# A change to a kernel

A Trainium2 kernel in Tile. Each change is traced through the code before it is run; then its result is given, and at the end why.

## The inputs

From the reference program:

~~~python
D_MODEL = 1024
BATCH = 1
SEQ = 1024
DEPTH = 2
CHUNK = 64
Q_BLOCK = 128
A_WIDTH = D_MODEL // 2
CONV_WIDTH = 31
B_WIDTH = D_MODEL // 2
LRU_BLOCKS = 8
LRU_BLOCK_DIM = B_WIDTH // LRU_BLOCKS
LRU_CONV_WIDTH = 4
LRU_C = 8.0
IN_WIDTH = 2 * A_WIDTH + 2 * B_WIDTH
DIFF_HEADS = D_MODEL // 128
DIFF_HEAD_DIM = 64
DIFF_V_DIM = 2 * DIFF_HEAD_DIM
QK_WIDTH = DIFF_HEADS * 2 * DIFF_HEAD_DIM
V_WIDTH = DIFF_HEADS * DIFF_V_DIM
ROPE_THETA = 10000.0
D_FF = ((8 * D_MODEL // 3 + 255) // 256) * 256
LN_EPS = 1e-5
DN_ALPHA = (2 * DEPTH) ** 0.25
DN_BETA = (8 * DEPTH) ** -0.25
N_EVEN = (DEPTH + 1) // 2
N_ODD = DEPTH // 2
NEG_INF = -1e30
DEPTH_2 = 1
N_MLSTM_HEADS = 4
MLSTM_WIDTH = D_MODEL // 2
V_HEAD_DIM = MLSTM_WIDTH // N_MLSTM_HEADS
QK_HEAD_DIM = V_HEAD_DIM // 2
QK_WIDTH_2 = N_MLSTM_HEADS * QK_HEAD_DIM
N_GATES = 4 * N_MLSTM_HEADS
CHUNK_2 = 128
N_FOURIER_GROUPS = 4
FOURIER_WIDTH = D_MODEL - MLSTM_WIDTH
FOURIER_GROUP_DIM = FOURIER_WIDTH // N_FOURIER_GROUPS
def setup_inputs(seed=0):
    out = dict(first_inputs(seed))
    for name, value in second_inputs(seed + 1).items():
        if name != "x":
            out[name + "_2"] = value
    return out
def setup_inputs(seed=0):
    import zlib
    import numpy as np
    out = dict(_drawn_inputs(seed))
    spreads = {}
    factors = {'even_cnorm_b': 3.012, 'even_b_a': 33.071, 'even_b_x': 8.0, 'odd_subln_g': 3.354}
    for name, (base, spread) in spreads.items():
        noise = np.random.default_rng([zlib.crc32(name.encode()), seed]).standard_normal(out[name].shape)
        drawn = base * np.exp(spread * noise) if base else spread * noise
        out[name] = __import__('jax').numpy.asarray(drawn.astype(out[name].dtype))
    for name, factor in factors.items():
        out[name] = (out[name] * factor).astype(out[name].dtype)
    return out
~~~

## The kernel

This version passes the check below. Parts that the changes do not touch are left out, as marked.

~~~python
# ... lines 1 to 5 stand in the diff
from concourse import mybir
from concourse.masks import make_identity
F32 = mybir.dt.float32
F32R = mybir.dt.float32r
BF16 = mybir.dt.bfloat16
AF = mybir.ActivationFunctionType
ALU = mybir.AluOpType
AX = mybir.AxisListType
P = 128
S = 1024
D = 1024
KT = D // P
NTT = S // P
H512 = 512
EPS = 1e-5
DN_ALPHA = 4.0 ** 0.25
ALPHA2 = 2.0 ** 0.25
LAMBDA_INIT = 0.8 - 0.6 * math.exp(-0.3)
NF1 = 2816 // P
NF2 = 4096 // P
NEG = -1.0e30
EARLY = (1, 1, 2, 2)
WD = {4: (0, 1, 1, 1, 1, 0, 0, 0), 6: (0, 1, 1, 1, 1, 1, 1, 0), 8: (1, 1, 1, 1, 1, 1, 1, 1)}
PARTS1 = ((8, "x"), (4, "u"), (4, "x"), (6, "u"))
PARTS2 = ((8, "x"), (6, "u"), (8, "x"), (6, "u"), (4, "x"))
L2 = 2
DV = 1
LEAD = 2
VU = ()
PK = 1
HM, HS, TQ, QO = 0, 2, 4, (0, 0, 0, 0, 0, 1, 1, 2)
LQ, QF = 5, (0, 0, 0, 0, 1, 1, 1, 1)
HT, HN, FT = (7,), (7,), 2
WS = 2
EV, AB = 1, 1
GC, GA = ((1,), (2, 3)), ((), (), (), ((0, 0),), ((1, 0), (0, 1)), ())
W0P, WOP, WQP, WVP = (), (), (), ()
ZU = 2
GR = ((8,), (9,), (10,), (4,), (5,), (6, 7, 11))
SG, SW, SH = 3, 9, 1
# ... lines 46 to 53 stand in the diff
NC1 = 0
EY = 2
W0 = 0
HA = 1
FF = (2, 2, 2, 2, 2, 2, 1, 1, 2, 1, 1, 2, 1, 1, 2, 1)
FW = (0, 0, 0, 0, 0, 0, 1, 1, 1, 1, 1, 1, 1, 1, 0, 0)
FE = (2, 2, 1, 1, 1, 0, 1, 0, 1, 0, 1, 0, 1, 0, 1, 1)
AF0, AS = 8, (0, 0, 0)
ME, MO = (0, 1, 2), (1, 0, 2)
NMV, N2 = 0, 1
LE, LO = 2, 2
LV, LF, TV, TF = 6, 4, 5, 3
COLS = {}
_n = 0
for _name, _w in (
    ("b_in", 16), ("conv_w", 124), ("conv_b", 4), ("cnorm_g", 4), ("cnorm_b", 4),
    ("lconv_w", 16), ("lconv_b", 4), ("b_a", 4), ("b_x", 4), ("lam", 4),
    ("subln_g", 1), ("b_ff1", 32), ("norm_w", 4), ("lqk", 4),
    ("b_ada", 32), ("mix_g0", 8), ("mix_b0", 8), ("ffn_g0", 8), ("ffn_b0", 8), ("mix_g1", 8),
    ("mix_b1", 8),
# ... lines 74 to 77 left out
ROWS = ["mix_g0", "mix_b0", "ffn_g0", "ffn_b0", "mix_g1", "mix_b1", "ffn_g1", "ffn_b1",
        "ln1_g", "ln1_b", "ln2_g", "ln2_b", "b_ff2", "b_gate", "c"] + [f"ada{m}" for m in range(6)]
# ... lines 80 to 83 left out
class Feat:
    def __init__(self, net):
        self.net, self.halves = net, [None, None]
    def __getitem__(self, h):
        if self.halves[h] is None:
            self.halves[h] = self.net.x16("xh"), self.net.x16("xl")
# ... lines 90 to 93 left out
class Blocks:
    def __init__(self, net):
        self.net, self.f, self.pairs, self.single = net, {}, {}, {}
    def pair(self, n):
        if n not in self.pairs:
            self.pairs[n] = self.net.x16("bh"), self.net.x16("bl")
        return self.pairs[n]
    def one(self, n):
        if n not in self.single:
            self.single[n] = [[self.net.u("bs", (P, 2, H512), F32R) for _ in range(2)] for _ in range(2)]
# ... lines 104 to 109 left out
    def put_one(self, n, j, src):
        hi, lo = self.one(n)
        for a in range(2):
            self.net.split(hi[a][:, :, blk(j)], lo[a][:, :, blk(j)], src[:, 2 * a:2 * a + 2, :])
    def put(self, i, f):
        self.f[i] = f
        if i < 4:
            hi, lo = self.pair("B")
            self.net.split(hi[:, :, blk(i)], lo[:, :, blk(i)], f)
        else:
            self.put_one("B22", i - 4, f[:, 4:8, :])
    def sums(self, i):
        j, v = i - 4, self.net.nc.vector
        r, l = self.f.pop(i), self.f.pop(j)
        ta, tb = (self.net.u("ts", (P, 2, 4, P)) for _ in range(2))
# ... lines 125 to 130 left out
        self.net.split(hi[:, :, blk(j)], lo[:, :, blk(j)], t8)
        self.put_one("T3", j, tb[:, 0])
        self.put_one("T4", j, tb[:, 1])
class Net:
    def __init__(self, ctx, tc, A):
# ... lines 136 to 139 left out
        self.cst = pool("cst", 1)
# ... lines 141 to 147 left out
        self.dram = pool("dr", 1, space=bass.MemoryType.DRAM)
        nc = self.nc
        self.ident = self.cst.tile([P, P], F32, name="ident")
        make_identity(nc, self.ident)
        self.col = self.cst.tile([P, NCOL], F32, name="col")
        nc.sync.dma_start(self.col, A["cols"])
        self.ones = self.cst.tile([P, P], F32, name="ones")
        nc.gpsimd.memset(self.ones, 1.0)
        self.mhalf = self.cst.tile([P, 8], F32, name="mhalf")
# ... lines 157 to 163 left out
    def u(self, name, shape=(P, D), dt=F32):
        return self.up.tile(list(shape), dt, tag="u", name=self.name(name))
    def x16(self, name, shape=(P, KT, H512), dt=F32R):
# ... lines 167 to 173 left out
    def pb(self, name):
        return self.psb.tile([P, D], F32, tag="b", name=self.name(name))
    def split(self, hi, lo, src, pool=False):
        self.nc.scalar.copy(hi, src)
        (self.nc.gpsimd if pool else self.nc.vector).tensor_sub(lo, src, hi.bitcast(F32))
    def raw(self, src, shape=(P, D)):
        r = self.rp.tile(list(shape), F32, tag="raw", name=self.name("raw"))
        self.nc.sync.dma_start(r, src)
        return r
    def wpair(self, r, shape=(P, D), up=False, pool=False):
# ... lines 184 to 190 left out
    def weight(self, src, shape=(P, KT, P), up=False, pool=False):
        return self.wpair(self.raw(src, shape), shape, up, pool)
# ... lines 193 to 197 left out
    def feat_steps(self, out, w, x, h):
        for k in range(KT):
            self.mm3(out, (w[0][:, k, :], w[1][:, k, :]),
                     (x[h][0][:, k, :], x[h][1][:, k, :]), k == 0, k == KT - 1)
            if k % 2:
                yield
# ... lines 204 to 206 left out
    def gb(self, g, b):
        t = []
        for n in (g, b):
            r = ROWS.index(n)
            t.append(self.u("gb"))
            self.nc.sync.dma_start(t[-1], self.A["rows"][r:r + 1, :].to_broadcast([P, D]))
# ... lines 213 to 217 left out
    def stats(self, t, n):
        nc = self.nc
        parts = (n + H512 - 1) // H512
        st = self.mp.tile([P, parts, 6], F32, tag=f"bn{parts}", name=self.name("st"), bufs=6)
        for j in range(parts):
# ... lines 223 to 231 left out
    def ln_stats(self, t):
        a = self.sums.pop(id(t), None)
        if a is None:
            mv, rs = self.stats(t, D)
# ... lines 236 to 238 left out
        nm, sq, rs = self.small("nm", 1), self.small("sq", 1), self.small("rs", 1)
        (nc.vector if NMV else nc.gpsimd).tensor_scalar(nm, a, -1.0 / D, None, op0=ALU.mult)
        junk = self.mp.tile([P, D], BF16, tag="t512", name=self.name("junk"), bufs=3)
        nc.scalar.activation(junk, t, AF.Square, bias=nm, accum_out=sq)
        self.rsqrt(rs, sq, 1.0 / D, EPS)
        self.moments[id(t)] = nm, rs, -1.0
    def ln_apply(self, t, gb=None, eng=None, out=None, acc=False, on_dve=False):
        nc = self.nc
        o = t if out is None else out
        mu, rs, sign = self.moments.pop(id(t))
        if gb is not None and eng is None:
# ... lines 250 to 252 left out
        elif on_dve:
            nc.vector.tensor_scalar(o, t, mu, rs, op0=ALU.subtract if sign > 0 else ALU.add, op1=ALU.mult)
        else:
            nm = self.small("nm", 1)
            nc.gpsimd.tensor_scalar(nm, mu, -sign, rs, op0=ALU.mult, op1=ALU.mult)
            nc.scalar.activation(o, t, AF.Identity, bias=nm, scale=rs)
            if gb is not None:
                eng[0].tensor_mul(o, o, gb[0])
                eng[1].tensor_add(o, o, gb[1])
    def pipe(self, stages, tiles=range(NTT)):
        n = len(tiles)
        for t in range(n + max(lag for lag, _ in stages)):
            for lag, f in stages:
                if 0 <= t - lag < n:
                    f(tiles[t - lag])
    def to_feat(self, t, i, x, g=None, b=None, nd=4, small=False):
        nc = self.nc
        if small:
            ps = [self.pa("tr") for _ in range(2)]
            pk = [ps[k // 4][:, blk(k % 4)] for k in range(KT)]
        else:
            p = self.pb("tr")
            pk = [p[:, blk(k)] for k in range(KT)]
        for k in range(KT):
            nc.tensor.transpose(pk[k], t[:, blk(k)], self.ident)
        if isinstance(x, Blocks):
            f = self.u("f", (P, KT, P))
            if g is None:
                for a in range(2):
                    src = ps[a] if small else p[:, half(a)]
                    nc.scalar.copy(f[:, 4 * a:4 * a + 4, :], src.rearrange("p (k t) -> p k t", k=4))
        elif g is not None:
            f = self.u("f", (P, KT, P))
        if g is not None:
            for k in range(KT):
# ... lines 288 to 293 left out
        elif not isinstance(x, Blocks):
# ... lines 295 to 300 left out
            f = p.rearrange("p (k t) -> p k t", k=KT)
# ... lines 302 to 306 left out
    def cols(self, name, n=KT):
        k = COLS[name]
        return self.col[:, k:k + n]
    def load_w_out(self, src, k0, pool=()):
        w = self.x16("woh", (P, 4, D)), self.x16("wol", (P, 4, D))
        for k in range(4):
            r = self.raw(src[:, k0 + k, :])
# ... lines 314 to 351 left out
    def mixer_even(self, xr, xn, start):
# ... lines 353 to 356 left out
        for h in range(2):
            r = self.rp.tile([P, KT, P], F32, tag="raw", name=self.name("raw"))
            w0.append([self.wp.tile([P, KT, P], F32R, tag="w", name=self.name("w0")) for _ in range(2)])
            for k in range(0, KT, 2):
# ... lines 361 to 381 left out
        ca = self.cst.tile([P, 8], F32, name="ca")
# ... lines 383 to 395 left out
        def a_proj(c):
# ... lines 397 to 402 left out
            if c > 0:
                proj(4 + c, gate)
                yield
                proj(c, val)
                return
            yield
# ... lines 409 to 452 left out
        def g_steps(cs):
            ws = [self.weight(A["w_in0"][8 + c], pool=8 + c in W0P) for c in cs]
            gs = [self.u("gel") for c in cs]
            for h in range(2):
                for c, w, g in zip(cs, ws, gs):
# ... lines 458 to 465 left out
                    yield
        def run(g):
            for _ in g:
                pass
        run(a_proj(0))
        conv(0, 0)
        for c in range(4):
# ... lines 473 to 478 left out
            run(g)
# ... lines 480 to 525 left out
        done = set()
        def once(f):
            def g(i):
                if (f, i) not in done:
                    done.add((f, i))
# ... lines 531 to 542 left out
        self.pipe(pre + [(2, prod_ab), (2, lambda i: prod_b(i + 4)), (3, norm)], range(4))
# ... lines 544 to 546 left out
        self.pipe(pre + [(0, lambda i: feat(i - 4)), (LE, prod_a), (LE + ME[0], more), (LE + ME[1], more),
                         (LE + ME[2], more), (LE + 1, norm), (LE + 2, feat), (LE + 3, more), (LE + 3, xn.sums)],
                  range(4, 8))
    def mixer_end(self, xr, xn, layer):
        def norm(i):
            self.ln_stats(xr[i])
            self.ln_apply(xr[i], on_dve=True)
            self.spill_x(layer, i, xr[i])
        def feat(i):
            self.to_feat(xr[i], i, xn, self.cols(f"mix_g{layer}"), self.cols(f"mix_b{layer}"), NDB[i], TSM)
# ... lines 557 to 564 left out
    def prepare(self, s0, s1, first=True, rest=True):
        nc, o = self.nc, {}
        shape = (P, KT, P)
# ... lines 568 to 600 left out
    def product(self, o, x, keep, finish, sum22, early):
        nc = self.nc
        if not early:
            px = self.corner(o, x, keep)
        py = self.pa("wy")
        self.term(py, o["S2"], x, "T2", True, True)
        nc.vector.tensor_add(py, py, keep)
        u2 = self.tmp("u2")
        nc.scalar.copy(u2, py)
        pz = self.pa("wz")
        self.term(pz, o["S1"], x, "T1", True, True)
        p5 = self.tmp("p5")
        nc.scalar.copy(p5, pz)
        nc.vector.tensor_add(pz, pz, u2)
        if not early:
            self.corner2(o, x, px, finish)
        self.term(py, o["S3"], x, "T3", False, True)
        sum22(py, p5)
        self.term(pz, o["S4"], x, "B22", False, True)
# ... lines 620 to 626 stand in the diff
        hd = [self.dram.tile([n, P, S], F32, name=self.name("hd")) for n, _ in parts]
        part_of = lambda f: max(j for j in range(len(parts)) if edges[j] <= f)
        ctx, kept = {}, {}
        def keep(q, m):
            n = q * nm + m
            if n // 2 not in kept:
                kept[n // 2] = self.u("keep", (P, 2, H512))
            return kept[n // 2][:, n % 2, :]
        def dst(q, i, h):
            c = ctx.setdefault(q, {})
            if i not in c:
                c[i] = self.u("g")
            return c[i][:, half(h)]
        def finisher(q, m):
            def finish(i, h, p):
                f, d = 2 * q + i, dst(q, i, h)
                done(m, f, d, p)
                if m == nm - 1:
                    j = part_of(f)
                    nc.sync.dma_start(hd[j][f - edges[j], :, half(h)], d)
# ... lines 647 to 654 left out
        order = [(q, m) for q in range(npair) for m in range(nm)]
        shares, begun, started = iter(EARLY), [], set()
# ... lines 657 to 659 left out
        def start():
            for _ in range(next(shares)):
                q, m = order[len(started)]
                started.add((q, m))
                o = self.prepare(src(2 * q, m), None, rest=False)
# ... lines 665 to 669 left out
        yield start
        def steps(n):
            if side is not None:
                for _ in range(n):
                    next(side, None)
        def prep(n):
            q, m = order[n]
            return self.prepare(src(2 * q, m), src(2 * q + 1, m), first=(q, m) not in started)
        def weights(j):
            n, kind = parts[j]
            out = ws[j] = []
            for f in range(edges[j], edges[j + 1]):
                r = down_weight(f)
                if kind == "u":
                    out.append(self.wpair(r, up=True))
                    yield
                    continue
                if (f - edges[j]) % 2 == 0:
                    t = self.x16("wd", (P, 4, D))
                e = 2 * ((f - edges[j]) % 2)
                self.split(t[:, e, :], t[:, e + 1, :], r)
                out.append((t[:, e, :], t[:, e + 1, :]))
                yield
        ws = {}
        o = prep(0)
        while begun:
            finish_first()
        for n, (q, m) in enumerate(order):
            nxt = prep(n + 1) if n + 1 < len(order) else None
            finish, sum22 = finisher(q, m)
            if nxt is None:
                for _ in weights(0):
                    pass
            self.product(o, x, keep(q, m), finish, sum22, (q, m) in started)
            if m == nm - 1:
                ctx.pop(q)
            if n % 2:
                kept.pop(n // 2)
            o = nxt
            steps(SD[n % 2])
        def tokens(j, i):
            n, hs = parts[j][0], []
            for a in range(0, n, 4):
                e = min(n, a + 4)
                shape = (P, 2, e - a, P)
                if add_half is None and j == len(parts) - 1:
                    t = self.rp.tile(list(shape), F32R, tag="raw", name=self.name("ht"))
                else:
                    t = self.wp.tile(list(shape), F32R, tag="w", name=self.name("ht"))
                raw = t[:, 1].bitcast(F32)
                nc.sync.dma_start(raw, hd[j][a:e, :, blk(i)].rearrange("f p t -> p f t"))
                self.split(t[:, 0], t[:, 1], raw)
                hs += [(t[:, 0, b, :], t[:, 1, b, :]) for b in range(e - a)]
            return hs
        todo = [(j, i) for j in range(len(parts)) for i in range(NTT)]
        hs = {}
        def ahead(n):
            if n < len(todo) and todo[n] not in hs:
                hs[todo[n]] = tokens(*todo[n])
        def before(j, i):
            n = NTT * j + i
            ahead(n)
            ahead(n + 1)
            if j == 0:
                load(i)
            return hs.pop((j, i)), ws[j]
        for j in range(len(parts) - 1):
            coming = weights(j + 1)
            for i in range(NTT):
                h, w = before(j, i)
                add(i, self.down_tile(i, h, w), j == 0, False)
                for _ in range(WD[parts[j + 1][0]][i]):
                    next(coming, None)
                steps(SDN[j])
            for _ in coming:
                pass
            ws.pop(j)
        last = len(parts) - 1
        if side is not None:
            for _ in side:
                pass
        def down(i):
            h, w = before(last, i)
            if add_half is not None and i in HT:
                for a in range(2):
                    p = self.pa("dn")
                    for j, l in enumerate(h):
                        self.mm3(p, l, [t[:, half(a)] for t in w[j]], j == 0, j == len(h) - 1)
# ... lines 758 to 764 stand in the diff
        wgu, wdn = A[f"w_gu{layer}"], A[f"w_dn{layer}"]
        st = {}
        def done(m, f, d, p):
            if m == 0:
                nc.scalar.activation(d, p, AF.Silu)
            else:
                nc.vector.tensor_mul(d, d, p)
        def load(i):
            if i == 0:
                st["gb"] = self.gb(f"mix_g{layer}", f"mix_b{layer}")
            xr.append(self.u("xr"))
            nc.sync.dma_start(xr[i], self.xs[layer][blk(i), :])
            nc.vector.tensor_mul(xr[i], xr[i], st["gb"][0])
            nc.vector.tensor_add(xr[i], xr[i], st["gb"][1])
        def add(i, p, first, last):
# ... lines 780 to 786 stand in the diff
        self.nc.sync.dma_start(self.xs[layer][blk(i), :], t)
    def tail(self, xr, g, b, after):
        st = {}
        x = Feat(self)
        self.qk0n = 0
        def norm(i):
            self.ln_stats(xr[i])
            self.ln_apply(xr[i], on_dve=True)
        def feat(i):
            if i == 0:
                st["gb"] = self.gb(g, b)
            self.to_feat(xr[i], i, x, self.cols(g), self.cols(b), small=TS0)
            self.nc.vector.tensor_mul(xr[i], xr[i], st["gb"][0])
            self.nc.vector.tensor_add(xr[i], xr[i], st["gb"][1])
        def fill(i):
            for _ in range(QO[i]):
                next(self.qk0)
                self.qk0n += 1
        return [(TV, lambda i: after(i, x)), (TQ, fill), (TF, feat), (1, norm)], x
    def odd_start(self):
        nc, A = self.nc, self.A
        self.spill = self.dram.tile([S, D], F32, name="spill")
# ... lines 809 to 819 left out
        self.nlam = self.cst.tile([P, 1], F32, name="nlam")
# ... lines 821 to 825 left out
    def v_tile(self, x, w, v, i):
        p = self.pa("pv")
        for k in range(KT):
            self.mm3(p[:, :256], x.rows(k, i),
                     (w[k // 4][0][:, k % 4, :], w[k // 4][1][:, k % 4, :]), k == 0, k == KT - 1)
            if k % 4 == 3:
                yield
# ... lines 833 to 844 left out
    def mixer_odd(self, x, xr, xn, start):
        nc, A = self.nc, self.A
        od = self.dram.tile([S, D], F32, name="od")
        qkt, vt, ohs, rope = {}, {}, {}, []
        def qk(hd):
# ... lines 850 to 852 left out
            qkt[hd] = sq, hh, kl
            if hd == 0:
# ... lines 855 to 860 left out
            if hd in (7, HM):
                order.sort(key=lambda e: e[1])
            for which, h in order:
                if which not in ws:
                    ws[which] = self.weight(A["w_qk"][2 * hd + which], pool=which in WQP)
# ... lines 866 to 868 left out
                yield from self.feat_steps(p, w, x, h)
# ... lines 870 to 887 left out
                if hd == 7 and (which, h) == (1, 0):
                    out["w0"] = self.load_w_out(A["w_out1"], 0)
        def vals(pair, part):
            if part == 0:
                vals.w = self.v_weights(pair)
                vt[pair] = [self.u("v", (P, 4, 2 * P)) for _ in range(2)]
            for i in range(4 * part, 4 * part + 4):
                yield from self.v_tile(x, vals.w, vt[pair], i)
        stage = {}
        def scores(hd, i):
            sq, hh, kl = qkt[hd]
# ... lines 899 to 905 left out
            def mm(m):
                if ps[m] is None:
# ... lines 908 to 935 left out
            stage[hd, i] = pm[0], r
        def trans(hd, i):
            pm, r = stage[hd, i]
# ... lines 939 to 947 left out
            stage[hd, i] = ats, r
        def pv(hd, i):
            ats, r = stage.pop((hd, i))
            v = vt[hd // 2]
            vo = P * (hd % 2)
            if i == 0:
                ohs[hd] = self.u("oh", (P, NTT, P))
            oh = ohs[hd]
# ... lines 956 to 962 left out
            rs = self.small("rs", 1)
            self.rsqrt(rs, ss, 1.0 / P, EPS)
            nc.vector.tensor_scalar(rs, rs, r[:, 0:1], 1.0 - LAMBDA_INIT, op0=ALU.mult, op1=ALU.mult)
            nc.vector.tensor_scalar_mul(oh[:, i, :], po[:, 0:P], rs)
            if i == NTT - 1 and hd < 7:
                nc.sync.dma_start(od[:, hd * P:(hd + 1) * P].rearrange("(i p) d -> p i d", p=P), oh)
        out = {}
        otile = {}
        def heads4(i, h0):
            o = self.u("o", (P, H512))
            n = 4 if h0 == 0 else 3
            nc.sync.dma_start(o[:, 0:n * P], od[blk(i), h0 * P:(h0 + n) * P])
            pt = self.pa("pt")
            for k in range(4):
                nc.tensor.transpose(pt[:, blk(k)], o[:, blk(k)] if k < n else ohs[7][:, i, :], self.ident)
            yh, yl = otile[i] = self.y_tile()
            p3 = pt.rearrange("p (k t) -> p k t", k=4)
            nc.scalar.mul(yh, p3, self.c("subln_g"))
            nc.vector.scalar_tensor_tensor(yl, p3, self.c("subln_g"), yh.bitcast(F32),
# ... lines 982 to 988 stand in the diff
                nc.sync.dma_start(xr[i], spill[blk(i), :])
                for h in range(2):
                    p = self.pa("pw")
                    self.rows_half(p, y, w, h)
                    nc.vector.scalar_tensor_tensor(xr[i][:, half(h)], xr[i][:, half(h)], DN_ALPHA, p,
                                                   op0=ALU.mult, op1=ALU.add)
                    if h == 0 and i < NTT - 1:
                        heads4(i + 1, 0)
                    yield
            out["w"] = self.load_w_out(A["w_out1"], 4)
        def o_prod(i):
            p = self.rows_out(otile.pop(i), out["w"])
            nc.vector.scalar_tensor_tensor(xr[i], xr[i], 1.0, p, op0=ALU.mult, op1=ALU.add,
                                           accum_out=self.sum_of(xr[i]) if SO else None)
        self.qk0 = qk(0)
        yield
# ... lines 1005 to 1011 stand in the diff
                    next(self.qk0)
                    self.qk0n += 1
            else:
                for _ in self.qk0:
                    pass
            scores(*steps[n])
        for _ in self.qk0:
            pass
        last = first4()
        fill = iter(())
        for n, (hd, i) in enumerate(steps):
            if i == 0:
                if hd < 7:
# ... lines 1025 to 1035 stand in the diff
                left = list(shares[hd])
            k = left[i]
            for _ in range((k + 1) // 2):
                next(fill, None)
            trans(hd, i)
            if n + LEAD < len(steps):
                if steps[n + LEAD][1] == 0:
                    assert sum(left[:i]) >= 16
                scores(*steps[n + LEAD])
            for _ in range(k // 2):
                next(fill, None)
            pv(hd, i)
        for _ in last:
            pass
        norm, feat = self.mixer_end(xr, xn, 1)
        more = lambda i: start() if i == NTT - 1 else None
        sums = lambda i: xn.sums(i) if i >= 4 else None
        self.pipe([(0, lambda i: heads4(i, 4)), (LO + MO[0], more), (LO + 2, feat), (LO + 1, norm), (LO, o_prod),
                   (LO + MO[1], more), (LO + MO[2], more), (LO + 3, more), (LO + 3, sums)])
    def ada(self):
        nc, A = self.nc, self.A
        self.mod = self.cst.tile([P, 32], F32, name="mod")
        self.modd = self.dram.tile([6, D], F32, name="modd")
        ca = self.u("cact")
        k = ROWS.index("c")
        nc.sync.dma_start(ca, A["rows"][k:k + 1, :].to_broadcast([P, D]))
        nc.scalar.activation(ca, ca, AF.Silu)
        def product(m, mc):
            add = 1.0 if m in (1, 2, 4, 5) else 0.0
            if m in (2, 5):
                return lambda: row(m, add, mc)
            j = 8 * (m - (m > 2))
            b0 = COLS["b_ada"] + j
            nc.vector.scalar_tensor_tensor(self.mod[:, j:j + 8], mc, add,
                                           self.col[:, b0:b0 + 8], op0=ALU.add, op1=ALU.add)
        def row(m, add, mc):
            r = self.rp.tile([P, D], F32, tag="raw", name=self.name("raw"))
            k = ROWS.index(f"ada{m}")
            nc.sync.dma_start(r[0:8, 0:P], A["rows"][k, :].rearrange("(j p) -> j p", p=P))
            p = self.pa("pm")
            nc.tensor.transpose(p[0:8, 0:P], mc, self.ident)
            nc.vector.scalar_tensor_tensor(r[0:8, 0:P], p[0:8, 0:P], add, r[0:8, 0:P], op0=ALU.add, op1=ALU.add)
            nc.sync.dma_start(self.modd[m, :].rearrange("(j p) -> j p", p=P), r[0:8, 0:P])
        todo = None
        for m in range(7):
            if m < 6:
                mc = self.small("mc", 8)
            for k in range(KT if m < 6 else KB + 1):
                yield
                if m < 6:
                    r = self.raw(A["w_ada"][m, k])
                    nc.vector.scalar_tensor_tensor(r, r, 1.0, ca, op0=ALU.mult, op1=ALU.mult,
                                                   accum_out=mc[:, k:k + 1])
                if k in (KA, KB) and todo is not None:
                    todo = todo()
            todo = lambda m=m, mc=mc: product(m, mc)
    def mod_row(self, m):
        r = self.u("mrow")
        self.nc.sync.dma_start(r, self.modd[m:m + 1, :].to_broadcast([P, D]))
        return r
    def b2_tail(self, xr):
        nc, A = self.nc, self.A
        self.spill2 = self.dram.tile([S, D], F32, name="spill2")
        st, x = {}, Feat(self)
        def norm1(i):
            if i == 0:
                st["gb"] = self.gb("ffn_g1", "ffn_b1")
            self.ln_apply(xr[i], st["gb"], acc=True)
            nc.sync.dma_start(self.spill2[blk(i), :], xr[i])
        def norm2(i):
            self.ln_apply(xr[i], on_dve=N2)
        def feat(i):
# ... lines 1108 to 1116 left out
            self.to_feat(xr[i], i, x, self.mod[:, 8:16], self.mod[:, 0:8], ND2[i], TS)
        def vals(i):
            self.v2_tile(x, st["w"], i, 0)
# ... lines 1120 to 1125 left out
        return [(1, stats), (L2, stats), (LV, vals), (LQ, fill), (LF, feat), (1, norm1), (L2, norm2)], x
    def kq_steps(self, x, t, up=False):
        w = self.weight(self.A["w_in2"][t], up=up)
        self.kq.append(self.u("kq"))
        for h in range(2):
            p = self.pa("pi")
            yield from self.feat_steps(p, w, x, h)
            self.nc.scalar.mul(self.kq[t][:, half(h)], p, 0.125 if t >= 2 else 1.0)
    def v2_weights(self, q):
        src, n, m = (self.A["w_vg2"], 3, 2 * P + 16) if q == 0 else (self.A["w_v2"], 4, 2 * P)
        w = []
        for k in range(0, KT, n):
            e = min(KT, k + n)
            hi, lo = self.weight(src[:, k:e, :], (P, e - k, m), q in VU)
            w += [(hi[:, j, :], lo[:, j, :]) for j in range(e - k)]
        return w
    def v2_tile(self, x, w, i, q):
        p = self.pa("pv")
        n = 2 * P + 16 * (q == 0)
        for k in range(KT):
            self.mm3(p[:, :n], x.rows(k, i), w[k], k == 0, k == KT - 1)
# ... lines 1147 to 1150 left out
        while h < 2:
            n = 4 * i + 2 * q + h
            run = min(2 - h, 7 - n % 7)
# ... lines 1154 to 1157 left out
            self.nc.scalar.copy(self.v1[n // 7][:, n % 7:n % 7 + run, 0:P],
                                p[:, h * P:(h + run) * P].rearrange("p (h d) -> p h d", d=P))
            h += run
    def block2_mix(self, x, xr, xn, start):
        nc, A = self.nc, self.A
        spill, v1 = self.spill2, self.v1
        ogd = self.dram.tile([4, P, S], F32, name="ogd")
        zd = self.dram.tile([4, P, S], F32, name="zd")
# ... lines 1166 to 1190 left out
        for src, dst in ((gf, RF), (gi, RI)):
# ... lines 1192 to 1194 left out
            nc.gpsimd.tensor_copy(f3(zf)[:, :, 0:4], f3(src)[:, :, 0:4])
            nc.gpsimd.tensor_copy(f3(zb)[:, :, 4:8], f3(src)[:, :, 4:8])
# ... lines 1197 to 1222 left out
        for t, src, sign in ((pw, RF, 1.0), (pm, M, -1.0)):
            nc.scalar.mul(t[0:8, :], src[0:8, :], sign)
            nc.vector.scalar_tensor_tensor(t[32:40, :], src[0:8, :], sign, t[0:8, :].bitcast(F32),
# ... lines 1226 to 1238 left out
        def proj_steps(t, evac):
            w = self.weight(A["w_in2"][t])
            for h in range(2):
# ... lines 1242 to 1244 left out
                yield
# ... lines 1246 to 1271 left out
        for src, t in ((ST, TM[0]), (STr, TM[1])):
            p = self.pb("ptm")
            for j in range(8):
                nc.tensor.transpose(p[:, blk(j)], src[:, blk(j)], self.ident)
# ... lines 1276 to 1310 left out
        def states():
            for c in range(7):
                for g in range(4):
# ... lines 1314 to 1330 left out
                    yield
        zs = self.small("zs", 8)
        zk = {}
        def feats():
# ... lines 1335 to 1349 left out
            for group in GR:
                es = [(evz if t < 8 else evo)(t % 4) for t in group]
                w = [self.weight(A["w_in2"][t]) for t in group]
                for h in range(2):
                    for n in range(len(group)):
# ... lines 1355 to 1357 left out
                        yield group is GR[-1] and (n, h) == (len(group) - 1, 0)
        H = {}
        def weights(pr, e, dst):
            es = slice(64 * e, 64 * e + 64)
            for d in range(2):
# ... lines 1363 to 1372 left out
                yield
            for h in range(2):
# ... lines 1375 to 1380 left out
                yield
        def heads(pr, ws):
            by_head(pr)
            hp = H[pr] = [self.u("H", (P, 4, 2 * P)) for _ in range(2)]
            for j in range(8):
                for e in range(2):
# ... lines 1387 to 1406 left out
                    yield
# ... lines 1408 to 1421 left out
        def fourier():
            for q in range(4):
                for a, m in ((0, CC), (1, SS)):
# ... lines 1425 to 1431 left out
                    yield
            acc2 = [self.pb("pf") for _ in range(2)]
            acc = [acc2[g // 2][:, half(g % 2)] for g in range(4)]
            for q in range(4):
                dt = self.weight(A["dft_t"][q], (P, 2, H512))
                for g in range(4):
# ... lines 1438 to 1440 left out
                    yield
# ... lines 1442 to 1450 left out
            for g in range(4):
# ... lines 1452 to 1457 left out
                yield
        yfs, y2s = [], []
        sg, ws = states(), None
        for n, free in enumerate(feats()):
# ... lines 1462 to 1468 left out
            if free:
                for _ in wg:
                    pass
                sc = self.x16("sc", (P, 4, D), F32)
# ... lines 1473 to 1477 left out
                zq = self.x16("zq", (P, 4, D), F32)
# ... lines 1479 to 1482 left out
            elif ws:
# ... lines 1484 to 1488 left out
        uv = [self.x16("uv", (P, 4, D)) for _ in range(2)]
# ... lines 1490 to 1512 left out
        def prod_f(i):
            p, y = self.pb("yo"), ys[i][0]
            ys[i][2] = p
            for h in range(2):
                for k in range(4):
                    self.mm3(p[:, half(h)], (y[0][k], y[1][k]),
                             (w[0][0][:, k, half(h)], w[0][1][:, k, half(h)]), k == 0, False)
                    if k % 2:
                        yield
        wm = []
        def load_m():
            for k in range(4):
                wm.append(self.weight(A["w_out2"][:, k, :], (P, D), k in WP))
        def early():
            for _ in fg:
                yield
# ... lines 1529 to 1531 left out
            yield
            for i in range(EY):
                yield from prod_f(i)
# ... lines 1535 to 1547 left out
        def moments(i):
# ... lines 1549 to 1559 left out
            nm = self.small("nm4", 4)
            nc.vector.scalar_tensor_tensor(nm, m3[:, :, 0], -1.0, rs, op0=ALU.mult, op1=ALU.mult)
            ys[i].append((nm, rs, hh))
            xr.append(self.u("xr"))
            nc.sync.dma_start(xr[i], spill[blk(i), :])
        def prep(i):
            og, (nm, rs, hh) = ys[i][1], ys[i].pop()
            for h in range(4):
                nc.scalar.activation(hh[h], hh[h], AF.Identity, bias=nm[:, h:h + 1], scale=rs[:, h:h + 1])
# ... lines 1569 to 1576 left out
        def prod(i):
            if ys[i][2] is None:
# ... lines 1579 to 1581 left out
            for h in range(2):
                for k in range(4):
                    self.mm3(p[:, half(h)], (y[0][:, k, :], y[1][:, k, :]),
                             (wm[k][0][:, half(h)], wm[k][1][:, half(h)]), False, k == 3)
            t = self.u("gm")
            nc.vector.tensor_mul(t, p, g1)
            nc.vector.scalar_tensor_tensor(xr[i], xr[i], ALPHA2, t, op0=ALU.mult, op1=ALU.add,
                                           accum_out=self.sum_of(xr[i]) if S2 else None)
        def norm1(i):
            self.ln_apply(xr[i], gb, acc=S3)
            self.spill_x(2, i, xr[i])
        def norm2(i):
            t = self.u("h2")
            self.ln_apply(xr[i], out=t, on_dve=True)
            h2[i] = t
        def feat(i):
            self.to_feat(h2.pop(i), i, xn, self.mod[:, 24:32], self.mod[:, 16:24], NDB[i], TF2)
        def more(i):
            if i == NTT - 1:
                start()
# ... lines 1602 to 1608 stand in the diff
        def done(m, f, d, p):
            nc.scalar.activation(d, p, AF.Relu, bias=self.c("b_ff1", f))
            nc.vector.tensor_mul(d, d, d)
        def down_weight(f):
            if f == 0:
                st["g2"] = self.mod_row(5)
            r = self.raw(A["w_f2"][f])
            nc.vector.tensor_mul(r, r, st["g2"])
            return r
        def load(i):
            if i == 0:
                st["b2"] = self.u("b2")
                r12 = ROWS.index("b_ff2")
                nc.sync.dma_start(st["b2"], A["rows"][r12:r12 + 1, :].to_broadcast([P, D]))
                nc.vector.tensor_mul(st["b2"], st["b2"], st["g2"])
            xr.append(self.u("xr"))
            nc.sync.dma_start(xr[i], self.xs[2][blk(i), :])
        def add(i, p, first, last):
            nc.vector.scalar_tensor_tensor(xr[i], xr[i], ALPHA2 if first else 1.0, p, op0=ALU.mult, op1=ALU.add,
                                           accum_out=self.sum_of(xr[i]) if last and S4 else None)
            if cnt[i] == 1:
                nc.vector.tensor_add(xr[i], xr[i], st["b2"])
            cnt[i] += 1
        def add_half(i, p, cs):
            nc.vector.tensor_add(xr[i][:, cs], xr[i][:, cs], p)
        def parts(i):
            return [half(0), half(1)] if i in HN else [slice(0, D)]
        def norm_a(i):
            if i == 0:
                st["gb"] = self.gb("ln2_g", "ln2_b")
            self.ln_stats(xr[i])
            t, g = xr[i], st["gb"][0]
            mu, _, sign = self.moments[id(t)]
            for c in parts(i):
                nc.vector.scalar_tensor_tensor(t[:, c], t[:, c], mu, g[:, c], op0=ALU.subtract if sign > 0 else ALU.add,
                                               op1=ALU.mult)
        def norm_b(i):
            t, b = xr[i], st["gb"][1]
            rs = self.moments.pop(id(t))[1]
            for c in parts(i):
# ... lines 1649 to 1655 stand in the diff
    out = {}
    x = g["x"][0]
    out["x"] = x
    out["xT"] = f(x.T.reshape(KT, P, 2, H512).transpose(2, 1, 0, 3))
    def tiles(w, n):
        k, m = w.shape
        return f(w.reshape(k // P, P, m // n, n).transpose(2, 1, 0, 3))
    def kmaj(w):
        return f(w.reshape(w.shape[0] // P, P, w.shape[1]).transpose(1, 0, 2))
    out["w_in0"] = tiles(g["even_w_in"][0], P)
    out["w_out0"] = kmaj(g["even_w_out"][0])
    wg = np.zeros((P, 8, P), np.float32)
    for j, n in enumerate(("even_w_a", "even_w_x")):
        for c in range(4):
            wg[0:64, 4 * j + c, 0:64] = g[n][0, 2 * c]
            wg[64:128, 4 * j + c, 64:128] = g[n][0, 2 * c + 1]
    out["w_gates"] = wg
    for l in range(2):
        a, b = tiles(g["ffn_w_gate"][l], P), tiles(g["ffn_w_up"][l], P)
        out[f"w_gu{l}"] = f(np.stack([a, b], axis=2))
        out[f"w_dn{l}"] = f(g["ffn_w_down"][l].reshape(NF1, P, D))
    wq = g["odd_w_qkv"][0]
    q, k = tiles(wq[:, :D], P), tiles(wq[:, D:2 * D], P)
    out["w_qk"] = f(np.stack([q, k], axis=1).reshape(16, P, KT, P))
    out["w_v"] = tiles(wq[:, 2 * D:], 2 * P)
# ... lines 1681 to 1702 left out
    put("b_ada", np.delete(g["b_ada_2"][0].reshape(6, D), (2, 5), 0).reshape(-1))
# ... lines 1704 to 1711 left out
    rows = np.zeros((len(ROWS), D), np.float32)
# ... lines 1713 to 1720 left out
    rows[15:21] = g["b_ada_2"][0].reshape(6, D)
    rows[13, :16] = g["b_gate_2"][0].reshape(4, 4)[[0, 2, 1, 3]].reshape(16)
    out["rows"] = rows
    out["w_ada"] = f(g["w_ada_2"][0].T.reshape(6, KT, P, D))
# ... lines 1725 to 1733 left out
    out["w_f2"] = f(g["w_ff2_2"][0].reshape(NF2, P, D))
# ... lines 1735 to 1743 left out
    t = np.arange(512, dtype=np.int64)[:, None]
    s_ = np.arange(1, 513, dtype=np.int64)[None, :]
    ang = 2.0 * math.pi * ((t * s_) % S) / S
    ct, st = np.cos(ang), np.sin(ang)
    st[:, 511] = 0.0
    st[0] = (-1.0) ** s_[0]
    out["dft_t"] = f(np.stack([ct, st], axis=1).reshape(4, P, 2, 512))
    a = np.arange(P)
    msk = np.zeros((P, 2, P), np.float32)
    msk[:, 0][a[:, None] > a[None, :]] = NEG
    msk[:, 1][a[:, None] < a[None, :]] = NEG
    out["mask"] = msk
    return out
def build(tc, A, out):
    with ExitStack() as ctx:
        net = Net(ctx, tc, A)
        xr, x = [], Blocks(net)
        stages, xo = net.tail(xr, "ffn_g0", "ffn_b0", net.odd_after(xr))
        run = net.ffn(x, xr, 0, stages)
# ... lines 1763 to 1769 stand in the diff
        for _ in odd:
# ... lines 1771 to 1777 stand in the diff
    import concourse.bacc as bacc
    from concourse.bass_utils import run_bass_kernel_spmd
    nc = bacc.Bacc("TRN2", target_bir_lowering=False, num_devices=1,
                   dynamic_dma_scratch_size=1024)
    arrays = layout(inputs)
    A = {}
    for n, a in arrays.items():
        A[n] = nc.dram_tensor(n, a.shape, mybir.dt.from_np(a.dtype), kind="ExternalInput").ap()
    out = nc.dram_tensor("y", (S, D), F32, kind="ExternalOutput").ap()
    with tile.TileContext(nc) as tc:
        build(tc, A, out)
    r = run_bass_kernel_spmd(nc, [arrays], core_ids=[0])
    return r.results[0]["y"].reshape(1, S, D)
~~~

## The check

Each version is built for the chip and then run in the instruction-level simulator with its race detector on. The run must end, and the outputs must be finite and agree with the reference within bounds. A version can fail by a data race, a semaphore race, a deadlock, NaN or inf, wrong values, a read of memory that it has not written, or a refusal by the build. The simulator fills memory that was never written with NaN and refuses most reads of bytes that still belong to an earlier tile. Tile gives a tile its slot at its first write; tiles of one tag take their slots in the order in which the code first writes them, while other ready work may be reordered; a deadlock over slots is found when the kernel is built.

## Change 1, to the kernel above

~~~diff
--- before.py
+++ after.py
@@ -1,5 +1,6 @@
 import math
 from contextlib import ExitStack
+from itertools import islice
 import numpy as np
 import concourse.bass as bass
 import concourse.tile as tile
@@ -46,8 +47,9 @@
 WE, WP = 0, (0, 1)
 LM, MF, AF2, TF2 = 5, (3,4,5), (0,1,2), True
 NDB = (4, 4, 4, 4, 2, 2, 2, 2)
-SD, SDN, KA, KB = (0, 1), (3, 1, 1, 0, 0), 1, 3
-FA, FB, FC = (3, 3, 3, 4, 4, 3, 2, 2), (4, 4, 4, 4, 1, 2, 2, 2), (2, 2, 2, 2, 1, 1, 1, 1)
+SD, SDN, KA, KB = (0, 1), (2, 1, 1, 0, 0), 1, 3
+FA, F5 = (3, 3, 3, 4, 4, 3, 2, 2), (2, 2, 3, 3, 3, 3, 2, 1)
+FB, FC = (4, 4, 4, 4, 4, 3, 2, 1), (2, 2, 2, 2, 1, 1, 1, 2)
 ND2 = (2,) * 8
 TS, TS0, TSM, T2 = True, False, True, 3
 SE, SO, S2, S3, S4 = 1, 0, 1, 0, 1
@@ -620,7 +622,7 @@
         finish(0, 1, pz)
         self.term(py, o["A22"], x, "T4", False, True)
         finish(1, 0, py)
-    def run_ffn(self, nf, x, src, nm, done, parts, down_weight, load, add, stages, side=None, add_half=None):
+    def run_ffn(self, nf, x, src, nm, done, parts, down_weight, load, add, stages, side=None, add_half=None, first_down=False):
         nc = self.nc
         npair = nf // 2
         edges = [sum(n for n, _ in parts[:j]) for j in range(len(parts) + 1)]
@@ -758,7 +760,7 @@
                     add_half(i, p, half(a))
                 return
             add(i, self.down_tile(i, h, w), False, True)
-        self.pipe([(0, down)] + stages if side is not None else stages + [(0, down)])
+        self.pipe([(0, down)] + stages if first_down else stages + [(0, down)])
         yield
     def ffn(self, x, xr, layer, stages, side=None):
         nc, A = self.nc, self.A
@@ -780,7 +782,7 @@
             nc.vector.scalar_tensor_tensor(xr[i], xr[i], DN_ALPHA if first else 1.0, p, op0=ALU.mult, op1=ALU.add,
                                            accum_out=self.sum_of(xr[i]) if last else None)
         return self.run_ffn(NF1, x, lambda f, m: wgu[f, :, m], 2, done, PARTS1, lambda f: self.raw(wdn[f]),
-                            load, add, stages, side)
+                            load, add, stages, side, first_down=layer == 1)
     def spill_x(self, layer, i, t):
         if i == 0:
             self.xs[layer] = self.dram.tile([S, D], F32, name=f"xs{layer}")
@@ -982,7 +984,6 @@
                                            op0=ALU.mult, op1=ALU.subtract)
         def first4():
             w = out["w0"]
-            heads4(0, 0)
             for i in range(NTT):
                 y = otile.pop(i)
                 xr.append(self.u("xr"))
@@ -1005,7 +1006,7 @@
         spill, nlam = self.spill, self.nlam
         vt[0] = self.v0
         steps = [(hd, i) for hd in range(8) for i in range(NTT)]
-        shares = [FA] * 6 + [FB, FC]
+        shares = [FA] * 5 + [F5, FB, FC]
         for n in range(LEAD):
             if HM == 0:
                 while self.qk0n < 9 + n * HS:
@@ -1025,11 +1026,14 @@
                     for _ in fill:
                         pass
                 def filler(hd=hd):
+                    if hd == 6:
+                        heads4(0, 0)
+                        yield from vals(3, 1)
                     if hd < 7:
                         yield from qk(hd + 1)
-                    if hd < 6:
+                    if hd < 5:
                         yield from vals(hd // 2 + 1, hd % 2)
-                    else:
+                    elif hd > 5:
                         for _ in last:
                             yield
                 fill = filler()
@@ -1602,7 +1606,7 @@
         stats = lambda i: self.ln_stats(xr[i])
         self.pipe([(3, stats), (4, stats), (1, prep), (3, norm1), (4, norm2), (2, prod)] + [(m, more) for m in MF]
                   + [(LM, feat), (0, moments), (LM + 1, more), (LM + 1, lambda i: xn.sums(i) if i >= 4 else None)])
-    def block2_ff(self, x, xr, out):
+    def block2_ff(self, x, xr, out, side):
         nc, A = self.nc, self.A
         st = {}
         cnt = [0] * NTT
@@ -1649,7 +1653,7 @@
                 nc.vector.scalar_tensor_tensor(t[:, c], t[:, c], rs, b[:, c], op0=ALU.mult, op1=ALU.add)
                 nc.sync.dma_start(out[blk(i), c], t[:, c])
         return self.run_ffn(NF2, x, lambda f, m: A["w_f1"][f], 1, done, PARTS2, down_weight, load, add,
-                            [(FT, norm_b), (1, norm_a)], add_half=add_half)
+                            [(FT, norm_b), (1, norm_a)], side, add_half=add_half)
 def layout(inp):
     f = lambda a: np.ascontiguousarray(np.asarray(a, dtype=np.float32))
     g = {k: f(v) for k, v in inp.items()}
@@ -1763,7 +1767,8 @@
         net.mixer_even([], x, next(run))
         xr, x = [], Blocks(net)
         stages, x2 = net.b2_tail(xr)
-        run1 = net.ffn(x, xr, 1, stages, net.ada())
+        ada = net.ada()
+        run1 = net.ffn(x, xr, 1, stages, islice(ada, 5 * KT + KB + 1))
         odd = net.mixer_odd(xo, [], x, next(run1))
         next(odd)
         next(run)
@@ -1771,7 +1776,7 @@
             pass
         next(run1)
         xr, x = [], Blocks(net)
-        run = net.block2_ff(x, xr, out)
+        run = net.block2_ff(x, xr, out, ada)
         net.block2_mix(x2, [], x, next(run))
         next(run)
 def kernel(**inputs):
~~~

### Trace

1. The hunks, in order.
   - The import adds `islice`.
   - Constants: `SDN[0]` goes 3 to 2, `F5` is new, and `FB` and `FC` change.
   - `run_ffn` gains `first_down`, and the last `pipe` chooses its order by it instead of by `side`.
   - `ffn` passes `first_down=layer == 1`.
   - `first4` loses `heads4(0, 0)`.
   - `shares` uses `F5` for head 5.
   - `filler` for head 6 starts with `heads4(0, 0)` and `vals(3, 1)`; head 5 loses its `vals`.
   - `block2_ff` takes `side` and hands it to `run_ffn`.
   - `build` splits one `ada` generator: 44 items to layer 1's FFN, the rest to `block2_ff`.
   - Buffers touched: `otile`, `vt[3]`, `od`, `modd`, `mod`, `cact` (tag "u"), raw tiles and `pa` banks.

2. Stage order. Formerly `side is not None` held only for layer 1's `ffn`. Now `first_down` is true for exactly layer 1, and `block2_ff`, which has gained a side, keeps the default False. The three orders are unchanged. Closed by `first_down=layer == 1`.

3. Values of head pair 3. Do the tokens of part 1 exist before `pv(6, 4)` reads `vt[3]`?
   - Part 0 runs at head 4 (4 // 2 + 1 = 3, part 0) and creates `vals.w` and `vt[3]`. No other `vals` runs between, since head 5 now has none.
   - `v_tile` shows a yield at k = 3 and k = 7, so four tiles give 8 yields, unless the left-out lines add some.
   - At head 6, `FB[:4]` gives 16 `next` calls before i = 4, so `vals(3, 1)` has ended by then. `pv(6, 0..3)` reads only part 0.

4. Queries and keys of heads 6 and 7.
   - `qk` has four (which, h) groups of four yields, 16 in all. The evacuation of a group runs on the `next` after its last yield.
   - Head 5: `F5[:6]` sums to 16, so the assertion holds, and (2+1)//2 = 1 more comes before `scores(6, 0)`. The 17th call does the last evacuation.
   - Head 6: `FB[:6]` = 23, plus 1, makes 24 calls before `scores(7, 0)`; 8 go to `vals` and 16 to `qk(7)`. The last evacuation needs call 25. Is it missed?
   - Head 7's `order.sort(key=lambda e: e[1])` puts both h = 0 groups first, so only (1, 1) is outstanding. The preamble for head 0 with the same sort begins scores after 9 calls, which likewise covers h = 0 only. Token block 0 evidently needs h = 0 alone, although the lines of `scores` are left out.
   - `scores(7, 1)` comes after 23 + 2 + 1 = 26 calls, so all is written by then. `FB` sums to 26, so `qk(7)` is finished before head 7 replaces `fill`.

5. `heads4(0, 0)`. It reads `od` columns of heads 0 to 3, each written at i = 7 of its own head, before head 6 starts. With h0 = 0, n = 4, so `ohs[7]` is not touched. `first4` pops `otile[0]` only after `qk(7)` has ended in the filler, so the tile and `out["w0"]` both exist. The longer slot life of the y tile cannot be summed, since `y_tile` is left out.

6. The split of `ada`, first half. `yield` stands before each body, so call j runs body j − 1.
   - Layer 1: npair = 11 and nm = 2 give 22 order entries. `SD = (0, 1)` gives 11 steps; the three down parts give 8·2 + 8·1 + 8·1 = 32. That makes 43, and the final drain takes the 44th.
   - `islice` stops at 5·8 + 3 + 1 = 44 without resuming the generator again. `ada` is suspended at the yield of m = 5, k = 3.
   - Bodies done: m = 0..4 in full and m = 5, k = 0..2. `product(4)` ran at m = 5, k = 1. Row 2 was written at m = 3, k = 3. So the parts of `self.mod` and modd row 2 that `block2_mix` uses are written.

7. The split, second half. Who writes `modd[5]` before `mod_row(5)` reads it?
   - The writer is `row(5, ...)`. `product(5)` returns a lambda at m = 6, k = KA = 1, and that lambda runs at m = 6, k = KB = 3. The latter is body 52, reached by call 53, the ninth call after the split.
   - The reader is `down_weight(0)`: `st["g2"] = self.mod_row(5)`, called from `weights(0)` under `if nxt is None`.

8. Count for `block2_ff`. NF2 = 32, so npair = 16 and nm = 1, and order has 16 entries.
   - `steps(SD[n % 2])` at the end of each trip takes 0 on even n and 1 on odd n.
   - First trip n = 0: no step. n = 1: call 45 runs body m = 5, k = 3. n = 7: the fourth call, 48, runs m = 5, k = 6. n = 13: the seventh call, 51, runs m = 6, k = 1, which only turns `todo` into the row lambda.
   - Trip n = 15: `prep(16)` is not made, `nxt` is None, and `for _ in weights(0)` runs before `product` and before that trip's step. `weights(0)` calls `down_weight(0)` and issues the DMA from `modd[5:6, :]`.
   - At that point 44 + 7 = 51 calls have been made and 53 are needed. Row 5 of `modd` has no writer yet.

9. Could anything else advance `ada`? `steps` is defined after `yield start` and is the printed consumer; the drain `for _ in side` stands after the down parts. The left-out lines of `finish_first` and `start` show no sign of using the side. In the old version the whole generator was drained inside layer 1, so the order held there.

10. Does Tile's tracking close it? It tracks dependencies from accesses already traced. A read traced before the write becomes a write-after-read edge, so the later `row(5)` waits for the read. Row 2's earlier write covers other bytes of the tile. The read takes 4 KiB of DRAM that nothing wrote; those bytes become `g2` and multiply into every down weight and into `b2`.

11. Other effects. `cact` stays live through `block2_mix` and holds one "u" slot longer; the pool size is left out, so a slot deadlock is possible but not shown. The `mc` tile of m = 5 also lives across the mix, under a tag that is not printed.

12. Weighing. Head 6 and 7 scheduling closes on counts. The fault met on every schedule is the early read of `modd[5]`, two calls ahead of its writer. The forecast is a read of memory never written; its visible form could also be NaN further on. A slot deadlock at build ranks lower, being unproved.

Verdict before the run: it reads memory that it has not written, or goes out of bounds (chance of passing: 6 in 100).

### Result

The version produced NaN or inf.

~~~text
NonfiniteError: modd_13604 has 131072 nan elements, 100%
~~~

## Trying a fix

Steps 7 and 8 found this. The 131072 elements are `mod_row(5)`'s broadcast of 128 × 1024, and 100% means that row 5 of `modd` was wholly unwritten. `down_weight(0)` must first finish the two calls still missing; draining there holds for any `SD`.

~~~diff
--- before.py
+++ after.py
@@ -1616,4 +1616,6 @@
         def down_weight(f):
             if f == 0:
+                for _ in side:
+                    pass
                 st["g2"] = self.mod_row(5)
             r = self.raw(A["w_f2"][f])
~~~

The drain runs the bodies m = 6, k = 2 and k = 3 before the read is traced, so `row(5, ...)` writes `modd[5]` first and Tile orders the read behind it. Later `next(side, None)` calls find an exhausted generator and do nothing. The row's raw and `pa` tiles move slightly earlier, between two products, which is a small slot risk. Wrong values hidden behind the NaN are possible, but the counts for heads 6 and 7 close. Chance of passing: 88 in 100.

The patched version passed the check.

The pass confirms that writing row 5 before `mod_row(5)` cures the fault, and the split of `ada` between the two consumers stays. The patched version was not run on a chip. Given up is the spreading of the last two calls over later steps. Another place to mend is the `islice` bound: two items more make 46 + 7 = 53 calls before `weights(0)`. No run tested that, and it would hold only for these counts.

## Why change 1 failed

Tile orders accesses as they are traced, so a write traced after a read cannot supply it; the simulator keeps the NaN fill in bytes that nothing wrote, as the check states. Before the change, layer 1's FFN drained the whole generator before `block2_ff` was traced.

A chip would be harmed too (not run): by the code, every down weight and `b2` would be multiplied by whatever DRAM held.

The trace in hindsight. The forecast found the right fault; its visible form was the NaN that step 12 allowed for. Step 8 decided it, and the recount agrees. Step 10 holds as well: the row is NaN at the read of `modd` itself. The run got past the build, so step 11's slot deadlock over `cact` did not occur, and the patched version passes with that tile still held across the mix. Steps 3, 4, 5, 9 and 11 lean on left-out lines (`v_tile`, `scores`, `y_tile`, `finish_first`, the "mc" tag). The finding leans on them only through step 9, and the message bears it out.

To carry over. When a side generator that writes a buffer is split or moved to another consumer, count the `next` calls made before the first traced read and compare them with the call that performs the write, including any lag in the generator.
